# Layer-1 conditioning: column sums by one-column matmuls, reordered start of the first phase, and later placement of the compression-embedding transpose

A Trainium2 kernel in Tile, reviewed for correctness before it was run.

## The reference

~~~python
import jax
import jax.numpy as jnp
from jax import lax
import numpy as np
D_MODEL = 1024
BATCH = 1
SEQ = 256
DEPTH = 2
N_MIXERS = 2
EPS = 1e-6
A_HEADS = 16
A_GROUPS = 4
A_HEAD_DIM = 64
A_WIDTH = A_HEADS * A_HEAD_DIM
CMP_LEN = 32
CMP_STRIDE = 16
CMP_HIDDEN = 256
SLC_LEN = 64
SLC_TOP = 16
WIN = 512
Q_BLOCK = 64
A_KV_COLS = 6 * A_GROUPS * A_HEAD_DIM
A_SPLITS = (A_WIDTH, A_WIDTH + A_KV_COLS, A_WIDTH + A_KV_COLS + 3 * A_HEADS)
A_IN_COLS = 2 * A_WIDTH + A_KV_COLS + 3 * A_HEADS
B_HEADS = 8
B_QK_DIM = 128
B_V_DIM = 256
B_WIDTH = B_HEADS * B_V_DIM
B_QK_COLS = 2 * B_HEADS * B_QK_DIM
CONV_WIDTH = 4
CHUNK = 64
B_SPLITS = (B_QK_COLS, B_QK_COLS + B_WIDTH, B_QK_COLS + B_WIDTH + B_HEADS,
            B_QK_COLS + B_WIDTH + 2 * B_HEADS, B_QK_COLS + 2 * B_WIDTH + 2 * B_HEADS)
B_IN_COLS = B_QK_COLS + 3 * B_WIDTH + 2 * B_HEADS
kernel_name = 'nsa_mlstm_hybrid_block'
def rmsnorm(x, g):
    xf = x.astype(jnp.float32)
    xf = xf * lax.rsqrt(jnp.mean(xf * xf, axis=-1, keepdims=True) + EPS)
    return xf.astype(x.dtype) * g
def alibi_slopes(n):
    return jnp.asarray(2.0 ** (-8.0 * np.arange(1, n + 1) / n), jnp.float32)
def masked_probs(s, mask):
    s = jnp.where(mask, s, -jnp.inf)
    m = jnp.max(s, axis=-1, keepdims=True)
    m = jnp.where(jnp.isfinite(m), m, 0.0)
    p = jnp.exp(s - m)
    return p / jnp.maximum(jnp.sum(p, axis=-1, keepdims=True), 1e-30)
def selection_overlap(seq):
    n_cmp = seq // CMP_STRIDE - CMP_LEN // CMP_STRIDE + 1
    n_sel = seq // SLC_LEN
    c0 = np.arange(n_cmp)[:, None] * CMP_STRIDE
    s0 = np.arange(n_sel)[None, :] * SLC_LEN
    ov = np.clip(np.minimum(c0 + CMP_LEN, s0 + SLC_LEN) - np.maximum(c0, s0), 0, None)
    return jnp.asarray(ov / CMP_LEN, jnp.float32)
def compress_tokens(kv, pe, w1, b1, w2, b2):
    B, S, G, DH = kv.shape
    r = CMP_LEN // CMP_STRIDE
    n_chunk = S // CMP_STRIDE
    n_cmp = n_chunk - r + 1
    chunks = kv.reshape(B, n_chunk, CMP_STRIDE, G, DH)
    blocks = jnp.concatenate([chunks[:, i:i + n_cmp] for i in range(r)], axis=2) + pe[:, None, :]
    flat = blocks.transpose(0, 1, 3, 2, 4).reshape(B, n_cmp, G, CMP_LEN * DH)
    return jax.nn.gelu(flat @ w1 + b1) @ w2 + b2
def nsa_mixer(h, w_in, cmp_pe, cmp_w1, cmp_b1, cmp_w2, cmp_b2, w_out):
    B, S, _ = h.shape
    G, HG, DH = A_GROUPS, A_HEADS // A_GROUPS, A_HEAD_DIM
    f32 = jnp.float32
    scale = DH ** -0.5
    slopes = alibi_slopes(A_HEADS).reshape(G, HG)
    q, kv, gate_logits, z = jnp.split(h @ w_in, A_SPLITS, axis=-1)
    q = q.reshape(B, S, G, HG, DH)
    kv = kv.reshape(B, S, 6, G, DH)
    t = jnp.arange(S)
    k_cmp = compress_tokens(kv[:, :, 0], cmp_pe[0], cmp_w1[0], cmp_b1[0], cmp_w2[0], cmp_b2[0])
    v_cmp = compress_tokens(kv[:, :, 1], cmp_pe[1], cmp_w1[1], cmp_b1[1], cmp_w2[1], cmp_b2[1])
    n_cmp = k_cmp.shape[1]
    end_c = jnp.arange(n_cmp) * CMP_STRIDE + (CMP_LEN - 1)
    dist_c = (t[:, None] - end_c[None, :]).astype(f32)
    s_cmp = jnp.einsum('bsghd,bcgd->bghsc', q, k_cmp).astype(f32) * scale - slopes[:, :, None, None] * dist_c
    p_cmp = masked_probs(s_cmp, dist_c >= 0)
    o_cmp = jnp.einsum('bghsc,bcgd->bsghd', p_cmp.astype(v_cmp.dtype), v_cmp)
    n_sel = S // SLC_LEN
    n_top = min(SLC_TOP, n_sel)
    imp = jnp.einsum('bghsc,cj->bgsj', p_cmp, selection_overlap(S))
    blk = jnp.arange(n_sel)[None, :]
    cur = (t // SLC_LEN)[:, None]
    forced = (blk == 0) | (blk == cur) | (blk == cur - 1)
    score = jnp.where(forced, jnp.inf, jnp.where(blk <= cur, imp, -jnp.inf))
    _, sel_idx = lax.top_k(score, n_top)
    k_slc = kv[:, :, 2].reshape(B, n_sel, SLC_LEN, G, DH).transpose(0, 3, 1, 2, 4)
    v_slc = kv[:, :, 3].reshape(B, n_sel, SLC_LEN, G, DH).transpose(0, 3, 1, 2, 4)
    gather = jax.vmap(jax.vmap(lambda blocks, ix: blocks[ix]))
    pad = ((0, 0), (WIN, 0), (0, 0), (0, 0))
    k_win = jnp.pad(kv[:, :, 4], pad)
    v_win = jnp.pad(kv[:, :, 5], pad)
    n_qb = S // Q_BLOCK
    q_blocks = jnp.moveaxis(q.reshape(B, n_qb, Q_BLOCK, G, HG, DH), 1, 0)
    idx_blocks = jnp.moveaxis(sel_idx.reshape(B, G, n_qb, Q_BLOCK, n_top), 2, 0)
    def query_block(args):
        j, qb, ib = args
        q0 = j * Q_BLOCK
        tq = q0 + jnp.arange(Q_BLOCK)
        ks = gather(k_slc, ib)
        vs = gather(v_slc, ib)
        key_pos = ib[..., None] * SLC_LEN + jnp.arange(SLC_LEN)
        dist = (tq[None, None, :, None, None] - key_pos).astype(f32)[:, :, None]
        s = jnp.einsum('bqghd,bgqnkd->bghqnk', qb, ks).astype(f32) * scale - slopes[None, :, :, None, None, None] * dist
        p = masked_probs(s.reshape(B, G, HG, Q_BLOCK, -1), (dist >= 0).reshape(B, G, 1, Q_BLOCK, -1))
        o_s = jnp.einsum('bghqm,bgqmd->bqghd', p.astype(vs.dtype), vs.reshape(B, G, Q_BLOCK, -1, DH))
        kw = lax.dynamic_slice_in_dim(k_win, q0, WIN + Q_BLOCK, axis=1)
        vw = lax.dynamic_slice_in_dim(v_win, q0, WIN + Q_BLOCK, axis=1)
        kpos = q0 - WIN + jnp.arange(WIN + Q_BLOCK)
        dist_w = tq[:, None] - kpos[None, :]
        mask_w = (dist_w >= 0) & (dist_w < WIN) & (kpos[None, :] >= 0)
        s = jnp.einsum('bqghd,bkgd->bghqk', qb, kw).astype(f32) * scale - slopes[None, :, :, None, None] * dist_w.astype(f32)
        p = masked_probs(s, mask_w)
        o_w = jnp.einsum('bghqk,bkgd->bqghd', p.astype(vw.dtype), vw)
        return o_s, o_w
    o_slc, o_win = lax.map(query_block, (jnp.arange(n_qb), q_blocks, idx_blocks))
    o_slc = jnp.moveaxis(o_slc, 0, 1).reshape(B, S, G, HG, DH)
    o_win = jnp.moveaxis(o_win, 0, 1).reshape(B, S, G, HG, DH)
    gates = jax.nn.sigmoid(gate_logits).reshape(B, S, 3, G, HG, 1)
    o = gates[:, :, 0] * o_cmp + gates[:, :, 1] * o_slc + gates[:, :, 2] * o_win
    y = o.reshape(B, S, A_WIDTH) * jax.nn.silu(z)
    return y @ w_out
def causal_conv(x, w, b):
    C = x.shape[-1]
    y = lax.conv_general_dilated(x, w[:, None, :], window_strides=(1,), padding=[(CONV_WIDTH - 1, 0)],
                                 dimension_numbers=('NWC', 'WIO', 'NWC'), feature_group_count=C)
    return y + b
def mlstm_chunkwise(q, k, v, i_pre, log_f):
    B, H, S, DK = q.shape
    DV = v.shape[-1]
    N, L = S // CHUNK, CHUNK
    f32 = jnp.float32
    q = q.reshape(B, H, N, L, DK)
    k = k.reshape(B, H, N, L, DK)
    v = v.reshape(B, H, N, L, DV)
    i_pre = i_pre.reshape(B, H, N, L)
    b = jnp.cumsum(log_f.reshape(B, H, N, L), axis=-1)
    g = b[..., -1]
    a = g[..., None] - b + i_pre
    m_loc = jnp.max(a, axis=-1)
    w = jnp.exp(a - m_loc[..., None])
    c_loc = jnp.einsum('bhnlk,bhnlv->bhnkv', k * w[..., None], v)
    n_loc = jnp.einsum('bhnl,bhnlk->bhnk', w, k)
    def step(carry, xs):
        c_st, n_st, m_st = carry
        c_l, n_l, m_l, g_l = xs
        m_new = jnp.maximum(g_l + m_st, m_l)
        s_old = jnp.exp(g_l + m_st - m_new)
        s_new = jnp.exp(m_l - m_new)
        c_next = s_old[..., None, None] * c_st + s_new[..., None, None] * c_l
        n_next = s_old[..., None] * n_st + s_new[..., None] * n_l
        return (c_next, n_next, m_new), (c_st, n_st, m_st)
    init = (jnp.zeros((B, H, DK, DV), f32), jnp.zeros((B, H, DK), f32), jnp.zeros((B, H), f32))
    xs = (jnp.moveaxis(c_loc, 2, 0), jnp.moveaxis(n_loc, 2, 0), jnp.moveaxis(m_loc, 2, 0), jnp.moveaxis(g, 2, 0))
    _, (c_prev, n_prev, m_prev) = lax.scan(step, init, xs)
    c_prev = jnp.moveaxis(c_prev, 0, 2)
    n_prev = jnp.moveaxis(n_prev, 0, 2)
    m_prev = jnp.moveaxis(m_prev, 0, 2)
    causal = jnp.tril(jnp.ones((L, L), bool))
    log_d = jnp.where(causal, b[..., :, None] - b[..., None, :] + i_pre[..., None, :], -jnp.inf)
    m_inter = b + m_prev[..., None]
    m_j = jnp.maximum(jnp.max(log_d, axis=-1), m_inter)
    s = jnp.einsum('bhnjk,bhnsk->bhnjs', q, k) * jnp.exp(log_d - m_j[..., None])
    w_inter = jnp.exp(m_inter - m_j)
    num = jnp.einsum('bhnjs,bhnsv->bhnjv', s, v) + w_inter[..., None] * jnp.einsum('bhnjk,bhnkv->bhnjv', q, c_prev)
    den = jnp.sum(s, axis=-1) + w_inter * jnp.einsum('bhnjk,bhnk->bhnj', q, n_prev)
    h = num / jnp.maximum(jnp.abs(den), jnp.exp(-m_j))[..., None]
    return h.reshape(B, H, S, DV)
def mlstm_mixer(h, w_in, conv_w, conv_b, gate_b, head_g, w_out):
    B, S, _ = h.shape
    H, DK, DV = B_HEADS, B_QK_DIM, B_V_DIM
    f32 = jnp.float32
    qk, v, gi, gf, og, z = jnp.split(h @ w_in, B_SPLITS, axis=-1)
    qk = jax.nn.silu(causal_conv(qk, conv_w, conv_b))
    q, k = jnp.split(qk, 2, axis=-1)
    q = q.reshape(B, S, H, DK).transpose(0, 2, 1, 3).astype(f32)
    k = k.reshape(B, S, H, DK).transpose(0, 2, 1, 3).astype(f32) * (DK ** -0.5)
    v = v.reshape(B, S, H, DV).transpose(0, 2, 1, 3).astype(f32)
    i_pre = (gi + gate_b[0]).astype(f32).transpose(0, 2, 1)
    log_f = jax.nn.log_sigmoid((gf + gate_b[1]).astype(f32)).transpose(0, 2, 1)
    hh = mlstm_chunkwise(q, k, v, i_pre, log_f)
    hh = hh * lax.rsqrt(jnp.mean(hh * hh, axis=-1, keepdims=True) + EPS)
    hh = hh.transpose(0, 2, 1, 3).reshape(B, S, B_WIDTH).astype(h.dtype) * head_g
    y = jax.nn.sigmoid(og) * hh * jax.nn.silu(z)
    return y @ w_out
def setup_inputs(seed: int = 0) -> dict:
    key = jax.random.key(seed)
    ks = jax.random.split(key, 20)
    D = D_MODEL
    n_a = (DEPTH + 1) // 2
    n_b = DEPTH // 2
    def nrm(k, shape, s):
        return jax.random.normal(k, shape, jnp.float32) * s
    x = nrm(ks[0], (BATCH, SEQ, D), 1.0)
    c = nrm(ks[1], (BATCH, D), 1.0)
    ada_w = nrm(ks[2], (DEPTH, D, 3 * D), 0.3 * D ** -0.5)
    ada_b = nrm(ks[3], (DEPTH, 3 * D), 0.01)
    norm_g = 1.0 + nrm(ks[4], (DEPTH, D), 0.02)
    final_g = 1.0 + nrm(ks[5], (D,), 0.02)
    a_w_in = nrm(ks[6], (n_a, D, A_IN_COLS), D ** -0.5)
    a_cmp_pe = nrm(ks[7], (n_a, 2, CMP_LEN, A_HEAD_DIM), 0.1)
    a_cmp_w1 = nrm(ks[8], (n_a, 2, CMP_LEN * A_HEAD_DIM, CMP_HIDDEN), (CMP_LEN * A_HEAD_DIM) ** -0.5)
    a_cmp_b1 = nrm(ks[9], (n_a, 2, CMP_HIDDEN), 0.01)
    a_cmp_w2 = nrm(ks[10], (n_a, 2, CMP_HIDDEN, A_HEAD_DIM), CMP_HIDDEN ** -0.5)
    a_cmp_b2 = nrm(ks[11], (n_a, 2, A_HEAD_DIM), 0.01)
    a_w_out = nrm(ks[12], (n_a, A_WIDTH, D), A_WIDTH ** -0.5)
    b_w_in = nrm(ks[13], (n_b, D, B_IN_COLS), D ** -0.5)
    b_conv_w = nrm(ks[14], (n_b, CONV_WIDTH, B_QK_COLS), CONV_WIDTH ** -0.5)
    b_conv_b = nrm(ks[15], (n_b, B_QK_COLS), 0.01)
    b_i_bias = nrm(ks[16], (n_b, B_HEADS), 0.1)
    b_f_bias = jnp.linspace(3.0, 6.0, B_HEADS, dtype=jnp.float32)[None, :] + nrm(ks[17], (n_b, B_HEADS), 0.1)
    b_gate_b = jnp.stack([b_i_bias, b_f_bias], axis=1)
    b_head_g = 1.0 + nrm(ks[18], (n_b, B_WIDTH), 0.02)
    b_w_out = nrm(ks[19], (n_b, B_WIDTH, D), B_WIDTH ** -0.5)
    return {'x': x, 'c': c, 'ada_w': ada_w, 'ada_b': ada_b, 'norm_g': norm_g, 'final_g': final_g,
            'a_w_in': a_w_in, 'a_cmp_pe': a_cmp_pe, 'a_cmp_w1': a_cmp_w1, 'a_cmp_b1': a_cmp_b1,
            'a_cmp_w2': a_cmp_w2, 'a_cmp_b2': a_cmp_b2, 'a_w_out': a_w_out,
            'b_w_in': b_w_in, 'b_conv_w': b_conv_w, 'b_conv_b': b_conv_b, 'b_gate_b': b_gate_b,
            'b_head_g': b_head_g, 'b_w_out': b_w_out}
def reference(x, c, ada_w, ada_b, norm_g, final_g,
              a_w_in, a_cmp_pe, a_cmp_w1, a_cmp_b1, a_cmp_w2, a_cmp_b2, a_w_out,
              b_w_in, b_conv_w, b_conv_b, b_gate_b, b_head_g, b_w_out):
    for i in range(DEPTH):
        shift, scale, gate = jnp.split(c @ ada_w[i] + ada_b[i], 3, axis=-1)
        h = rmsnorm(x, norm_g[i]) * (1.0 + scale[:, None, :]) + shift[:, None, :]
        li = i // N_MIXERS
        if i % N_MIXERS == 0:
            y = nsa_mixer(h, a_w_in[li], a_cmp_pe[li], a_cmp_w1[li], a_cmp_b1[li],
                          a_cmp_w2[li], a_cmp_b2[li], a_w_out[li])
        else:
            y = mlstm_mixer(h, b_w_in[li], b_conv_w[li], b_conv_b[li], b_gate_b[li],
                            b_head_g[li], b_w_out[li])
        x = x + gate[:, None, :] * y
    return rmsnorm(x, final_g)
_drawn_inputs = setup_inputs
def setup_inputs(seed=0):
    import zlib
    import numpy as np
    out = dict(_drawn_inputs(seed))
    spreads = {}
    factors = {'ada_b': 8.0,
     'norm_g': 8.0,
     'final_g': 7.202,
     'a_cmp_pe': 7.765,
     'a_cmp_b1': 21.575,
     'a_cmp_b2': 42.338,
     'b_conv_b': 200.0,
     'b_head_g': 136.634}
    for name, (base, spread) in spreads.items():
        noise = np.random.default_rng([zlib.crc32(name.encode()), seed]).standard_normal(out[name].shape)
        drawn = base * np.exp(spread * noise) if base else spread * noise
        out[name] = jnp.asarray(drawn.astype(out[name].dtype))
    for name, factor in factors.items():
        out[name] = (out[name] * factor).astype(out[name].dtype)
    return out
~~~

## The kernel before

This version passed the check below.

Parts that the change does not touch are left out, as marked.

~~~python
import numpy as np
import concourse.bacc as bacc
import concourse.bass as bass
import concourse.tile as tile
from concourse import mybir
from concourse.bass_utils import run_bass_kernel_spmd
F32 = mybir.dt.float32
F32R = mybir.dt.float32r
BF16 = mybir.dt.bfloat16
I32 = mybir.dt.int32
AF = mybir.ActivationFunctionType
OP = mybir.AluOpType
AX = mybir.AxisListType
P = 128
SEQ = 256
D = 1024
KC = D // P
SLOPES = [float(np.float32(2.0 ** (-8.0 * h / 16))) for h in range(1, 17)]
BIG = 1e32
class Kernel:
    def __init__(self, nc, tc, t):
        self.nc, self.tc, self.t = nc, tc, t
# ... lines 23 to 26 left out
    def bank(self, i):
        return self.pp.tile([P, 512], F32, name=self.nm("bank"), tag=f"b{i}", bufs=1)
    def T(self, pool, shape, dt=F32, tag=None, bufs=1):
        tag = tag or self.nm("one")
        return pool.tile(shape, dt, name=self.nm(tag), tag=tag, bufs=bufs)
    RAW = 10
    SMALL = 20
    WBUF = 6
    def stream_init(self):
        self.queue, self.loaded, self.pos, self.rpos = [], 0, 0, 0
        self.homes, self.guests, self.guests_in = {}, {}, False
        self.raws, self.parts, self.used, self.live = {}, {}, set(), []
        self.explicit, self.spare = False, {}
        self.mpos, self.pending, self.weighted = 0, [], ()
# ... lines 41 to 45 left out
    def _room(self, n):
        if n in self.homes:
            tag, part, bufs = self.homes[n]
            before = [m for m in self.homes if m < n and self.homes[m][0] == tag]
            if bufs == 1:
                return self.guests_in and (part or self.used.issuperset(before))
        else:
            before, bufs = [m for m in range(n) if m not in self.homes], self.RAW
        return self.used.issuperset(before[: max(0, len(before) - bufs + 1)])
    def _load_one(self):
# ... lines 56 to 62 left out
        else:
            raw = self.pw.tile([P, 1024], F32, name=self.nm("raw"), tag="raw", bufs=self.RAW)
# ... lines 65 to 69 left out
        for dst, src in pieces:
            self.nc.sync.dma_start(dst(v), src)
        if self.small and self.loaded >= self.SMALL:
            self.nc.sync.dma_start(*self.small.pop(0))
        self.raws[self.loaded] = v
        self.loaded += 1
    def take_raw(self, count):
        self._load()
        out = []
        for _ in range(count):
# ... lines 80 to 83 left out
            while n >= self.loaded:
                self._load_one()
            out.append(self.raws.pop(n))
            self.used.add(n)
        return out
# ... lines 89 to 119 left out
    def part_tiles(self, m):
# ... lines 121 to 123 left out
        return [self.pw.tile([P, 1152], F32R, name=self.nm(tag), tag=tag, bufs=self.WBUF)[:, c0 : c0 + 1024] for tag in ("wh", "wl")]
    def make_hi(self, m):
        while m >= self.loaded:
            self._load_one()
        raw = self.raws.pop(m)
        if m in self.weighted:
            self.nc.vector.tensor_tensor(raw[:, 512:], raw[:, 512:], self.gate1[:, 512:], op=OP.mult)
# ... lines 131 to 143 left out
        for v, src in views:
            self.nc.scalar.activation(v(hi), src, AF.Copy)
        return m, hi, lo, views
    def make_lo(self, m, hi, lo, views):
# ... lines 148 to 154 left out
        self._load()
        self.pending.append(self.make_hi(self.mpos))
        self.mpos += 1
    def lo_next(self):
        self.make_lo(*self.pending.pop(0))
        self._load()
    def split_next(self):
        self.hi_next()
        self.lo_next()
    def rsqrt(self, pool, v, n):
        nc = self.nc
        y = self.T(pool, [P, 8], tag="rs_y", bufs=2)[:, :n]
        a = self.T(pool, [P, 8], tag="rs_a", bufs=2)[:, :n]
        nc.vector.tensor_tensor(y.bitcast(I32), v.bitcast(I32), self.int1[:, :n], op=OP.logical_shift_right)
        nc.vector.tensor_tensor(y.bitcast(I32), y.bitcast(I32), self.intm[:, :n], op=OP.bitwise_xor)
        nc.vector.tensor_scalar(y, y, 1.8352579509690352e-20, None, op0=OP.mult)
        for _ in range(3):
            nc.vector.scalar_tensor_tensor(a, y, -0.5, v, op0=OP.mult, op1=OP.mult)
            nc.vector.tensor_tensor(a, a, y, op=OP.mult)
            nc.vector.scalar_tensor_tensor(y, a, 1.5, y, op0=OP.add, op1=OP.mult)
        return y
    def rms_rsqrt(self, ss, n, bias=None):
        nc, pc = self.nc, self.pc
        bias = self.eps if bias is None else bias
        S = lambda tag: self.T(pc, [P, 2], tag=tag, bufs=2)[:, :n]
        s, v, y, a = S("rq_s"), S("rq_v"), S("rq_y"), S("rq_a")
        nc.scalar.activation(s, ss, AF.Sqrt, scale=1.0 / D, bias=bias)
        nc.vector.tensor_scalar(v, ss, 1.0 / D, bias, op0=OP.mult, op1=OP.add)
        nc.vector.reciprocal(y, s)
        nc.vector.tensor_tensor(a, y, y, op=OP.mult)
        nc.vector.scalar_tensor_tensor(a, a, -0.5, v, op0=OP.mult, op1=OP.mult)
        nc.vector.scalar_tensor_tensor(y, a, 1.5, y, op0=OP.add, op1=OP.mult)
        return y
    def ada_rows(self, bank, raws, n=512, blocks=None):
        nc = self.nc
        w = int(raws[0].shape[2])
        per = int(raws[0].shape[1])
        for b in blocks or range(n // w):
            for k in range(2):
                for j in range(4):
                    kc = j + 4 * k
                    nc.tensor.matmul(
                        bank[32 * j : 32 * j + 32, b * w : b * w + w], self.crep[:, kc], raws[(b * KC + kc) // per][:, kc % per],
                        start=(k == 0), stop=(k == 1), tile_position=(0, 32 * j),
                    )
    def build(self):
        nc, tc = self.nc, self.tc
        with (
            tc.tile_pool(name="pc", bufs=1) as self.pc,
            tc.tile_pool(name="pw", bufs=1) as self.pw,
            tc.tile_pool(name="pp", bufs=1, space=bass.MemoryType.PSUM) as self.pp,
        ):
            with tc.tile_pool(name="p1", bufs=1) as self.p1:
                self.setup()
                self.layer1()
            with tc.tile_pool(name="p2", bufs=1) as self.p2:
                self.layer2()
    def warm(self, n, i=7):
        b = self.bank(i)
        for _ in range(n):
            self.nc.tensor.matmul(b, self.still[:, 0:P], self.still, start=True, stop=True)
    def setup(self):
        nc, t, pc = self.nc, self.t, self.pc
        self.x = self.T(pc, [P, 2, D])
        self.hbuf = self.T(pc, [P, 2 * KC * SEQ + 80], F32R)
        self.h_views(0)
        xr = t["x"][0].rearrange("(a p) d -> p a d", p=P)
        row = lambda ap: ap.rearrange("(a p) -> a p", p=P)
        prc = self.T(self.p1, [32, P])
        nc.sync.dma_start(prc[0:8], row(t["c"][0]))
        nc.scalar.dma_start(prc[8:16], row(t["norm_g"][0]))
        nc.scalar.dma_start(prc[16:32], row(t["ada_b"][0, 0:2048]))
        for a in range(2):
            nc.sync.dma_start(self.x[:, a], xr[:, a])
        prab = self.T(self.p1, [P, 256], tag="prab")
        prm, pre = prab[:120, 0:P], prab[:33, P:256]
        nc.sync.dma_start(pre[0:32], t["a_cmp_pe"][0].rearrange("j (u r) d -> (j u) (r d)", r=2))
        nc.sync.dma_start(pre[32:33].rearrange("o (j d) -> o j d", j=2), t["a_cmp_b2"][0, 0:1].unsqueeze(1).to_broadcast([1, 2, 64]))
        g = nc.gpsimd
        still = self.still = self.T(self.p1, [P, 512], BF16, tag="y32", bufs=2)
        nc.vector.memset(still, 0.0)
        self.warm(9)
        self.eps = self.T(pc, [P, 1])
        g.memset(self.eps, 1e-6)
        self.ident = self.T(pc, [P, P])
        g.memset(self.ident, 0.0)
        g.affine_select(self.ident, self.ident, pattern=[[-1, P]], compare_op=OP.not_equal, fill=1.0, base=0, channel_multiplier=1)
        self.sel = self.T(pc, [P, P])
        g.memset(self.sel, 0.0)
        for j in range(4):
            g.memset(self.sel[32 * j : 32 * j + 1], 1.0)
        early = self.T(self.p1, [P, 1024], tag="early")
        self.b1bc = early[:, 0:256]
        self.b2v = self.T(self.p1, [P, 64])
        self.w2k = early[:, 256:512].rearrange("p (a j d) -> p a j d", a=2, j=2)
        self.w2v = self.T(self.p1, [P, 2, 64])
        self.bif = self.T(pc, [8, 2])
        for j in range(2):
            g.dma_start(self.bif[:, j : j + 1], t["b_gate_b"][0, j].rearrange("(h o) -> h o", o=1))
        self.int1 = self.T(pc, [P, 8], I32)
        self.intm = self.T(pc, [P, 8], I32)
        g.memset(self.int1, 1)
        g.memset(self.intm, 0x7FFFFFFF)
        self.dm = self.T(self.p1, [P, 4, SEQ])
        for j in range(4):
            g.iota(self.dm[:, j], pattern=[[-1, SEQ]], base=P, channel_multiplier=1, allow_small_or_imprecise_dtypes=True)
            if j:
                g.tensor_scalar(self.dm[:, j], self.dm[:, j], 4.0 ** -j, None, op0=OP.mult)
            g.affine_select(self.dm[:, j], self.dm[:, j], pattern=[[-1, SEQ]], compare_op=OP.is_ge, fill=BIG, base=P, channel_multiplier=1)
        self.dc = early[:, 512:1024].rearrange("p (a i g s) -> p a i g s", a=2, i=4, g=4)
        for a in range(2):
# ... lines 266 to 276 left out
        g.tensor_copy(self.mask, m32)
        g.tensor_copy(self.identb, self.ident)
        nc.vector.tensor_copy(self.selh, self.ident[:, 32:40])
        nc.vector.tensor_copy(self.selh[0:8], self.ident[0:8, 0:8])
        self.slc = self.T(self.p1, [P, 4])
        for i in range(4):
            g.memset(self.slc[:, i : i + 1], SLOPES[i])
        self.prc, self.prm, self.pre = prc, prm, pre
    def small_loads(self):
        nc, t = self.nc, self.t
# ... lines 287 to 293 left out
        for j in range(2):
            self.small.append((self.b1bc[64 * j : 64 * j + 64], t["a_cmp_b1"][0, j].partition_broadcast(64)))
        self.small.append((self.b2v, t["a_cmp_b2"][0, 1].partition_broadcast(P)))
        for n, w in enumerate((self.w2k[:, 1], self.w2v)):
            self.small.append((w, t["a_cmp_w2"][0, n].rearrange("(p a) d -> p a d", a=2)))
# ... lines 299 to 301 left out
    def layer1(self):
        nc, t, pc, p1 = self.nc, self.t, self.pc, self.p1
        ident = self.ident
        self.stream_init()
        win = t["a_w_in"][0]
# ... lines 307 to 323 left out
        winr = win.rearrange("(k p) m -> p k m", p=P)
        def cols_block(k0, kn, c0, n):
            self.add("s", [P, kn, n], (lambda v: v, winr[:, k0 : k0 + kn, c0 : c0 + n]))
        def hidden(u):
            for j in range(2):
# ... lines 329 to 345 left out
    def first_phase(self, place):
        nc, pc, p1, ident = self.nc, self.pc, self.p1, self.ident
        self.explicit = True
        bt = self.bank(6)
        nc.tensor.transpose(bt[:, 0:32], self.prc, ident[:32, :32])
        self.warm(6)
        pca = self.pca = self.T(pc, [P, 96])
        nc.vector.tensor_copy(pca[:, 0:32], bt[:, 0:32])
        self.crep = self.T(pc, [P, KC, 32])
        nc.vector.tensor_copy(self.crep, pca[:, 0:8].unsqueeze(2).to_broadcast([P, 8, 32]))
        nc.vector.tensor_scalar(pca[:, 24:32], pca[:, 24:32], 1.0, None, op0=OP.add)
        xT = self.T(p1, [P, KC, SEQ], tag="xT")
        ss = self.T(p1, [P, 56], tag="ss2")[:, 0:2]
# ... lines 359 to 370 left out
        r = self.rms_rsqrt(ss, 2)
        for cs in (slice(0, P), slice(P, D)):
            nc.vector.tensor_scalar(xn[1][:, cs], self.x[:, 1, cs], r[:, 1:2], None, op0=OP.mult)
            nc.scalar.activation(xn[0][:, cs], self.x[:, 0, cs], AF.Copy, scale=r[:, 0:1])
        def rows():
            bank = self.bank(7)
            self.ada_rows(bank, self.take_raw(4))
            A = self.T(pc, [P, 512], tag="adaA", bufs=2)
            nc.vector.tensor_copy(A, bank)
            return A
        def columns(kk, A):
            cols = self.ada_sums(A, 8, 16, 24, kk, 7, "cols", 2)
            return [(cols[:, n : n + 1], cols[:, 2 + n : 3 + n]) for n in range(2)]
        def modulate(kk, cols):
            sh, sc = cols
            nc.vector.tensor_scalar(self.hh[:, kk], xT[:, kk], sc, sh, op0=OP.mult, op1=OP.add)
            h32 = self.T(p1, [P, SEQ], tag="y32", bufs=2)
            nc.scalar.activation(h32, xT[:, kk], AF.Identity, bias=sh, scale=sc)
            return h32
        def rest(kk, h32):
            nc.vector.tensor_sub(self.hl[:, kk], h32, self.hh[:, kk].bitcast(F32))
        def transposed(kc, n, b):
            b = b.rearrange("p (k m) -> p k m", k=n)
            for k in range(n):
                for a in range(2):
                    nc.tensor.transpose(b[:, k, a * P : a * P + P], xn[a][:, (kc + k) * P : (kc + k) * P + P], ident)
            return xT[:, kc : kc + n], b
        def proj(kk):
            for n, c0 in ((8, 0), (6, 4)) if kk < KC - 1 else ((6, 4), (8, 0)):
                wh, wl = self.take()
                order = [*range(0, n, 2), *range(1, n, 2)] if kk == 0 and n == 8 else range(n)
                for m in range(3):
                    for ch in order:
                        out = acc[c0 + ch // 2][:, (ch % 2) * 256 : (ch % 2) * 256 + 256]
                        w, h = ((wh, self.hh), (wl, self.hh), (wh, self.hl))[m]
                        nc.tensor.matmul(out, w[:, ch * P : ch * P + P], h[:, kk], start=(kk == 0 and m == 0 and ch % 2 == 0), stop=(kk == 7 and m == 2), skip_group_check=True)
                        yield
        bank, raws = self.bank(7), self.take_raw(4)
        A = self.T(pc, [P, 512], tag="adaA", bufs=2)
        sums = self.T(pc, [P, 4], tag="cols", bufs=4)
        def turned(cb, k0, k1):
            for k in range(k0, k1):
                nc.tensor.transpose(cb[:, k * P : k * P + P], A[:, k * P : k * P + P], ident)
        def summed(cb, k0, k1):
            cs = slice(k0 * P, k1 * P)
            rows = cb[:, cs].rearrange("p (k j r) -> p k j r", j=4, r=32)[:, :, :, 0]
            nc.vector.tensor_reduce(sums[:, k0:k1], rows, axis=AX.X, op=OP.add)
            if k0 == 0:
                nc.vector.tensor_tensor(sums[:, 0:2], sums[:, 0:2], pca[:, 16:18], op=OP.add)
            else:
                n = k0 - 2
                nc.vector.scalar_tensor_tensor(sums[:, k0:k1], sums[:, k0:k1], pca[:, 24 + n : 25 + n], pca[:, 8 + n : 9 + n], op0=OP.add, op1=OP.mult)
        self.ada_rows(bank, raws, 512, (0,))
        nc.tensor.transpose(bt[:, 32:65], self.pre, ident[:33, :33])
        copies = [transposed(2 * k, 2, self.bank(k)) for k in range(4)]
        self.guests_in = True
        nc.vector.tensor_copy(pca[:, 32:65], bt[:, 32:65])
        nc.vector.tensor_copy(A[:, 0:256], bank[:, 0:256])
        for k in range(2):
            nc.vector.tensor_copy(*copies[k])
            nc.scalar.activation(*copies[2 + k], AF.Copy)
        cb = self.bank(6)
        turned(cb, 0, 2)
        summed(cb, 0, 2)
        self.warm(2, 5)
        self.ada_rows(bank, raws, 512, (1,))
        m, hi, lo, views = self.make_hi(place[0][0])
        nc.vector.tensor_copy(A[:, 256:384], bank[:, 256:384])
        turned(cb, 2, 3)
        summed(cb, 2, 3)
        h32 = modulate(0, (sums[:, 0:1], sums[:, 2:3]))
        self.make_lo(m, hi, lo, views)
        rest(0, h32)
        nc.vector.tensor_copy(A[:, 384:512], bank[:, 384:512])
        self.make(place[0][1])
        cols = [(sums[:, 1:2], sums[:, 3:4])]
        acc = self.acc = [self.bank(i) for i in range(7)]
        when = {1: (28, 33), 3: (20, 26), 5: (14, 20), **{kk: (None, 22) for kk in (0, 2, 4, 6)}}
        for kk in range(KC):
            for n, _ in enumerate(proj(kk)):
                if (kk, n) == (0, 20):
                    b7 = self.bank(7)
                    turned(b7, 3, 4)
                    summed(b7, 3, 4)
                if kk < KC - 1:
                    start, end = when[kk]
                    if n == start:
                        A = rows()
                    elif n == (10 if kk else 18):
                        parts = self.make_hi(place[kk + 1][0])
                    elif n == end:
                        if start:
                            cols = columns(kk + 1, A)
                        h32 = modulate(kk + 1, cols.pop(0))
                        self.make_lo(*parts)
                        rest(kk + 1, h32)
                        self.make(place[kk + 1][1])
                elif not n:
                    self.mpos = max(place[kk]) + 1
                    self.split_next()
                elif n == 17:
                    self.evac_cmp(acc[4:6])
    def evac_cmp(self, accs):
        nc, p1 = self.nc, self.p1
        self.E, self.F = [], {}
        for n, acc in enumerate(accs):
            E = self.T(p1, [P, 4, 17, 8], tag="tz", bufs=2)
            self.E.append(E)
            nc.vector.memset(E[:, :, 16], 0.0)
            src = acc.rearrange("p (c x r) -> p c r x", c=2, r=2)
            for half in range(2):
                for par in range(2):
                    dst = E[64 * par : 64 * par + 64, half::2, 0:16].rearrange("p c s u -> p c (s u)")
                    nc.scalar.activation(dst, src[64 * half : 64 * half + 64, :, par], AF.Copy)
            self.embed(n, 0, nc.vector)
        for n in range(2):
            self.embed(n, 1, nc.gpsimd)
        for j in range(2):
            nc.gpsimd.tensor_copy(self.w2k[:, 0, j], self.w2k[:, 1, 0])
        nc.gpsimd.tensor_copy(self.w2k[:, 1, 0], self.w2k[:, 1, 1])
    def embed(self, n, o, eng):
        F = self.F[n, o] = self.T(self.p1, [P, 8, 4, 16], tag="PT", bufs=4)
        pe = self.pca[:, 32 + 16 * n + 8 * o : 40 + 16 * n + 8 * o]
        eng.tensor_tensor(F.rearrange("p u g s -> p g s u"), self.E[n][:, :, o : 16 + o], pe.unsqueeze(1).unsqueeze(1).to_broadcast([P, 4, 16, 8]), op=OP.add)
    def dup_split(self, K, br, acc):
        nc = self.nc
        KH, KL = K
        src = [acc[64 * half : 64 * half + 64].rearrange("p (c k) -> p c k", c=2) for half in range(2)]
        sl = lambda t, h, half: t[64 * h : 64 * h + 64, half::2, br * SEQ : br * SEQ + SEQ]
        for half in range(2):
            nc.scalar.activation(sl(KH, half, half), src[half], AF.Copy)
        for half in range(2):
            nc.vector.tensor_sub(sl(KL, half, half), src[half], sl(KH, half, half).bitcast(F32))
        def again(K, half):
            return sl(K, 1 - half, half), sl(K, half, half).bitcast(F32)
        def high():
            for half in range(2):
                nc.scalar.activation(*again(KH, half), AF.Copy)
        def low():
            for half in range(2):
                nc.vector.tensor_copy(*again(KL, half))
        return high, low
    def gemm_tok(self, out, wh, wl, kk, a, first, last):
        nc = self.nc
        sl = slice(a * P, a * P + P)
        nc.tensor.matmul(out, self.hh[:, kk, sl], wh, start=first, stop=False, skip_group_check=True)
        nc.tensor.matmul(out, self.hh[:, kk, sl], wl, start=False, stop=False, skip_group_check=True)
        nc.tensor.matmul(out, self.hl[:, kk, sl], wh, start=False, stop=last, skip_group_check=True)
    def nsa(self, acc):
        nc, t, p1, pc, ident = self.nc, self.t, self.p1, self.pc, self.ident
        KH = self.KH = self.T(p1, [P, 4, 512], F32R, tag="KH")
        KL = self.KL = self.T(p1, [P, 4, 512], F32R, tag="KL")
        V = self.V = [self.T(p1, [P, 2, SEQ]) for _ in range(2)]
        G = self.G = self.T(p1, [P, 2, 48])
        self.gate0, self.cols1 = self.T(pc, [P, D], tag="gate"), []
        Q = self.Q = []
        self.st, self.PT, self.f, self.zb = {}, {}, {}, {}
        def queries(i):
# ... lines 529 to 536 left out
            for lo, src, hi in parts:
                nc.scalar.activation(hi, src, AF.Copy, scale=sc)
            for lo, src, hi in parts:
                nc.vector.scalar_tensor_tensor(lo, src, sc, hi.bitcast(F32), op0=OP.mult, op1=OP.subtract)
# ... lines 541 to 547 left out
        def ws_block(b, k):
            wh, wl = self.take()
            for ch in range(2):
                for k4 in range(4):
                    sl = slice(k4 * 256 + ch * P, k4 * 256 + ch * P + P)
                    self.gemm_ws(b[:, ch * 256 : ch * 256 + 256], wh[:, sl], wl[:, sl], 4 * k + k4, first=(k == 0 and k4 == 0 and ch == 0), last=(k == 1 and k4 == 3))
        def vg_block(n):
            wh, wl = self.take()
            for a in range(2):
                for k in range(3 if n < 2 else 2):
                    sl = slice(k * 304, k * 304 + 304)
                    self.gemm_tok(bg[a][:, 0:304], wh[:, sl], wl[:, sl], 3 * n + k, a, first=(n + k == 0), last=(3 * n + k == 7))
        def vs_block(b, k):
            wh, wl = self.take()
            for a in range(2):
                for k4 in range(4):
                    sl = slice(k4 * 256, k4 * 256 + 256)
                    self.gemm_tok(b[:, a * 256 : a * 256 + 256], wh[:, sl], wl[:, sl], 4 * k + k4, a, first=(k == 0 and k4 == 0 and a == 0), last=(k == 1 and k4 == 3))
        high0, low0 = self.dup_split((KH, KL), 0, acc[6])
        self.split_next()
        self.split_next()
        b7 = self.bank(7)
        ws_block(b7, 0)
        queries(0)
        hidden(0)
        self.split_next()
        queries(1)
        ws_block(b7, 1)
        high0()
        high1, low1 = self.dup_split((KH, KL), 1, b7)
        self.split_next()
        low0()
# ... lines 580 to 592 left out
        for a in range(2):
            nc.scalar.activation(V[1][:, a], bg[a][:, 0:256], AF.Copy)
            nc.scalar.activation(G[:, a], bg[a][:, 256:304], AF.Tanh, scale=0.5)
        nc.vector.tensor_scalar(G, G, 1.0, 0.25, op0=OP.add, op1=OP.mult)
        b7 = self.bank(7)
        vs_block(b7, 0)
        self.hi_next()
        self.lo_next()
# ... lines 601 to 611 left out
        self.hi_next()
        vs_block(b7, 1)
        nc.scalar.activation(V[0].rearrange("p a k -> p (a k)"), b7, AF.Copy)
        nc.vector.scalar_tensor_tensor(h1, h2, 1.0, h1, op0=OP.add, op1=OP.mult)
        self.lo_next()
# ... lines 617 to 622 left out
        for k in range(2):
            nc.tensor.transpose(b[:, k * P : k * P + P], h1.rearrange("p (m k) -> p k m", k=2)[:, k], ident)
        hk = self.T(p1, [P, 2, 64])
        hv = self.T(p1, [P, 2, 2, 64])
        bv = b[:, 0:256].rearrange("p (k j m) -> p k j m", k=2, j=2)
        nc.vector.tensor_copy(hk, bv[:, :, 0])
        nc.vector.tensor_copy(hv, bv[:, :, 1].unsqueeze(2).to_broadcast([P, 2, 2, 64]))
        self.T_pair(0, 1)
        self.go(z, 12)
# ... lines 632 to 635 left out
        for k in range(2):
            nc.tensor.matmul(kb[:, 64:128], hv[:, k].rearrange("p d m -> p (d m)"), self.w2v[:, k], start=(k == 0), stop=(k == 1), skip_group_check=True)
        nc.tensor.transpose(kb[:, 128:248], self.prm, ident[:120, :120])
        kc = self.T(p1, [P, 4, 32])
        nc.gpsimd.memset(kc, 0.0)
        nc.vector.tensor_scalar(kc[:, :, 0:16], kb[:, 0:64].rearrange("p (g s) -> p g s", g=4), 0.5, self.pca[:, 64:65], op0=OP.mult, op1=OP.add)
        v32 = self.T(p1, [P, P], tag="m32")[:, 0:64]
        nc.vector.scalar_tensor_tensor(v32, kb[:, 64:128], 0.5, self.b2v, op0=OP.mult, op1=OP.add)
        Vc = self.Vc = [self.T(p1, [P, 256], F32R, tag=tag).rearrange("p (g d) -> p g d", g=4) for tag in ("prab", "Vl")]
        vm = self.T(p1, [P, SEQ], tag="y32", bufs=2).rearrange("p (g d) -> p g d", g=4)
        nc.vector.tensor_tensor(vm, v32.unsqueeze(1).to_broadcast([P, 4, 64]), self.gmask.unsqueeze(2).to_broadcast([P, 4, 64]), op=OP.mult)
        nc.scalar.activation(Vc[0], vm, AF.Copy)
        nc.vector.tensor_sub(Vc[1], vm, Vc[0].bitcast(F32))
        self.go(z, 4)
        self.z_tanh(0)
        self.z_out(0)
        pcb = self.pcb = self.T(pc, [P, 96])
        nc.scalar.activation(pcb[:, 0:80], kb[:, 152:232], AF.Copy)
        nc.scalar.activation(pcb[:, 80:96], kb[:, 232:248], AF.Copy, scale=0.5)
        nc.vector.tensor_copy(self.pca[:, 65:89], kb[:, 128:152])
        nc.vector.tensor_scalar(self.pca[:, 81:89], self.pca[:, 81:89], 1.0, None, op0=OP.add)
        St = [self.T(p1, [P, 2, SEQ], tag="y32", bufs=2) for _ in range(2)]
        def cmp_scores(i2):
# ... lines 659 to 850 left out
    def gate_steps(self, n, bi, b2=None):
# ... lines 852 to 856 left out
        A = self.T(self.pc, [P, 512], tag="adaA", bufs=2)
# ... lines 858 to 865 left out
    def cols_steps(self, s, bi):
# ... lines 867 to 871 left out
        A = self.T(self.pc, [P, 512], tag="adaA", bufs=2)
# ... lines 873 to 876 left out
    def S(self, n):
        nc, p1 = self.nc, self.p1
        i, gp = n // 2, n % 2
        Q, KH, KL = self.Q[i], self.KH, self.KL
# ... lines 881 to 965 left out
    def stream_rest(self):
# ... lines 967 to 1008 left out
        self.weighted = range(len(self.queue) - 4, len(self.queue))
    def wo_stream(self, wo, k0, k1):
        for k in range(k0, k1):
            self.add("t", [P, 1024], (lambda v: v, wo[k * P : k * P + P]))
# ... lines 1013 to 1036 left out
    def gate_rows(self, l, n, out, bi):
# ... lines 1038 to 1043 left out
        A = self.T(self.pc, [P, 512], tag="adaA", bufs=2)
# ... lines 1045 to 1048 left out
        nc.vector.tensor_copy(out[:, 512 * n : 512 * n + 512], bank)
    def out_proj(self, pieces, ends, N, parts, rows, pin=False):
        nc = self.nc
        def mm(k, wh, wl, a, c0, c1, out, pin=False):
# ... lines 1053 to 1093 left out
    def turn(self):
# ... lines 1095 to 1107 left out
        held = {}
        def last(a, half, ks):
            for k in ks:
                self.out_mm(k, *held[k], a, *pieces[a][half])
# ... lines 1112 to 1145 left out
        def rest(a, k4):
            ks, sl = slice(4 * k4, 4 * k4 + 4), slice(a * P, a * P + P)
            nc.vector.tensor_sub(self.hl[:, ks, sl], h32[a, k4][1], self.hh[:, ks, sl].bitcast(F32))
        def products(out, blocks, a, n, ms=range(3)):
            per = 1024 // n
            for m in ms:
# ... lines 1152 to 1181 left out
        A = self.T(pc, [P, 512], tag="adaA", bufs=2)
# ... lines 1183 to 1219 left out
        GT = self.T(pc, [P, 2, 16])
# ... lines 1221 to 1253 left out
    def layer2(self):
# ... lines 1255 to 1258 left out
        V = self.T(p2, [P, 2, 8, 258], F32R, tag="V")
        VL = [self.T(p2, [P, 2, 258], F32R, tag=f"num{h}") for h in range(8)]
        NUM = {}
# ... lines 1262 to 1290 left out
        GF = self.T(p2, [P, 2, 2, 8])
# ... lines 1292 to 1319 left out
        DT = self.T(p2, [P, 8, 384], tag="DT")
# ... lines 1321 to 1333 left out
        for a in range(2):
            nc.tensor.transpose(b[:, 8 * a : 8 * a + 8], M[:, a * P : a * P + P], ident[:8, :8])
        nc.vector.tensor_copy(GF[:, 1].rearrange("p a h -> p (a h)"), b[:, 0:16])
        QK = self.T(p2, [P, 16, SEQ], tag="QK")
# ... lines 1338 to 1351 left out
        def head(h):
# ... lines 1353 to 1359 left out
            pl = self.T(p2, [P, 384], F32R, tag="pl", bufs=2)
            nc.scalar.activation(ph, pt, AF.Copy)
            nc.vector.tensor_sub(pl, pt, ph.bitcast(F32))
            n0, n1 = self.bank(4 + 2 * (h % 2)), self.bank(5 + 2 * (h % 2))
# ... lines 1364 to 1374 left out
        def factor(b4):
            hs = slice(4 * b4, 4 * b4 + 4)
            S = lambda tag: self.T(p2, [P, 2, 4], tag=tag, bufs=2)
            dn, v = S("dn"), S("fv")
# ... lines 1379 to 1414 left out
        def y_unit(h, y):
            b = self.bank(6)
            for c in range(2):
                for a in range(2):
                    nc.tensor.transpose(b[:, c * SEQ + a * P : c * SEQ + a * P + P], y[:, a, 256 * (h % 2) + c * P : 256 * (h % 2) + c * P + P], ident)
            for c in range(2):
                nc.scalar.activation(yh[:, 2 * h + c], b[:, c * SEQ : c * SEQ + SEQ], AF.Copy, scale=pcb[:, 80 + 2 * h + c : 81 + 2 * h + c])
            for c in range(2):
                k = 2 * h + c
# ... lines 1424 to 1440 left out
        pieces = [[(512 * half, 512 * half + 512, self.bank(2 * a + half)) for half in range(2)] for a in range(2)]
        rows = lambda k: (yh[:, k], yl[:, k])
        def wide_bs():
            return [self.bank(4 + a) for a in range(2)]
        def project(parts, ends=None):
            for a, c0, c1, out in self.out_proj(pieces, ends, 16, parts, rows, True):
                if c0 == 0:
                    v, part = self.eps, None
                cs, n = slice(c0, c1), c1 - c0
                xs = self.x[:, a, cs]
                self.residual(p2, None if c0 else self.gate1, a, c0, c1, out)
                if part:
# ... lines 1453 to 1458 left out
                else:
                    nc.scalar.activation(out, xs, AF.Square, accum_out=ss[:, 0:1])
                    if not a or not c0:
                        nc.vector.tensor_tensor(xo[:, a, cs], xs, finalg[:, cs], op=OP.mult)
                if c1 < D:
                    part = ss[:, 0:1], ss[:, 1:2]
# ... lines 1465 to 1469 left out
                if a:
                    quarter = lambda v, q: v.rearrange("p (h q d) -> p h q d", h=2, q=2)[:, :, q]
                    for q, dma in ((0, nc.sync), (1, nc.scalar)):
                        v = slice(256 * q, 256 * q + 256)
                        w = slice(512 + 256 * q, 768 + 256 * q)
                        nc.scalar.activation(xo[:, a, v], xo[:, a, v], AF.Copy, scale=r)
                        nc.vector.scalar_tensor_tensor(xo[:, a, w], self.x[:, a, w], r, finalg[:, w], op0=OP.mult, op1=OP.mult)
                        dma.dma_start(quarter(o, q), quarter(xo[:, a], q))
                else:
                    for os in (slice(0, 512), slice(512, D)):
                        nc.scalar.activation(xo[:, a, os], xo[:, a, os], AF.Copy, scale=r)
                        nc.sync.dma_start(o[:, os], xo[:, a, os])
        self.gate1 = self.T(pc, [P, D], tag="gate")
        ones = self.T(p2, [P, P], F32R)
# ... lines 1484 to 1503 left out
            ys[n] = z_post(n, tg, bs)
            if n == 2:
                y = ys.pop(1)
                for h in range(2, 4):
                    y_unit(h, y)
                project(range(0, 4))
        y = ys.pop(3)
        for h in range(6, 8):
            y_unit(h, y)
        project(range(8, 12))
        for a in range(2):
            self.residual(p2, self.gate1, a, *pieces[a][1])
        ends = [pieces[0][0], (512, 1024, self.bank(4))], [pieces[1][0], (512, 768, self.bank(5)[:, 0:256]), (768, 1024, self.bank(7)[:, 0:256])]
        with self.tc.manual_schedule(engines={mybir.EngineType.DVE, mybir.EngineType.Activation}):
            project(range(12, 16), ends)
    def gemm_ws(self, out, wh, wl, kk, first, last, skip=True):
        nc = self.nc
        nc.tensor.matmul(out, wh, self.hh[:, kk], start=first, stop=False, skip_group_check=skip)
        nc.tensor.matmul(out, wh, self.hl[:, kk], start=False, stop=False, skip_group_check=skip)
        nc.tensor.matmul(out, wl, self.hh[:, kk], start=False, stop=last, skip_group_check=skip)
    def ada_cols(self, raws, g0, b0, s0, s, bi, tag, w):
        nc, pca = self.nc, self.pca
        n = 2 * w * P
        bank = self.bank(bi)
        self.ada_rows(bank, raws, n)
        A = self.T(self.pc, [P, 512], tag="adaA", bufs=2)
        nc.vector.tensor_copy(A[:, :n], bank[:, :n])
        return self.ada_sums(A, g0, b0, s0, s, bi, tag, w)
    def ada_sums(self, A, g0, b0, s0, s, bi, tag, w, full=False):
        nc, pca = self.nc, self.pca
        n = 2 * w * P
        bank = self.bank(bi)
        for k in range(2 * w):
            nc.tensor.transpose(bank[:, k * P : k * P + P], A[:, k * P : k * P + P], self.ident)
        cols = self.T(self.pc, [P, 4], tag=tag, bufs=4)[:, : 2 * w]
        rows = bank[:, :n].rearrange("p (k j) -> p k j", j=P) if full else bank[:, :n].rearrange("p (k j r) -> p k j r", j=4, r=32)[:, :, :, 0]
        nc.vector.tensor_reduce(cols, rows, axis=AX.X, op=OP.add)
        both = cols.rearrange("p (b k) -> p b k", b=2)
        nc.vector.tensor_tensor(both, both, pca[:, b0 : b0 + 16].rearrange("p (b k) -> p b k", b=2)[:, :, s : s + w], op=OP.add)
        nc.vector.tensor_tensor(cols[:, w : 2 * w], cols[:, w : 2 * w], pca[:, g0 + s : g0 + s + w], op=OP.mult)
        return cols
def build(nc, tc, arrays):
    t = {}
    for name, a in arrays.items():
        t[name] = nc.dram_tensor("in_" + name, a.shape, F32, kind="ExternalInput").ap()
    t["out"] = nc.dram_tensor("out", (1, SEQ, D), F32, kind="ExternalOutput").ap()
    Kernel(nc, tc, t).build()
def kernel(**inputs):
    arrays = {k: np.ascontiguousarray(v) for k, v in inputs.items()}
    nc = bacc.Bacc("TRN2", target_bir_lowering=False, num_devices=1, dynamic_dma_scratch_size=4096)
    with tile.TileContext(nc, schedule_with_timeline_sim=True) as tc:
        build(nc, tc, arrays)
    r = run_bass_kernel_spmd(nc, [{"in_" + k: v for k, v in arrays.items()}], core_ids=[0])
    return r.results[0]["out"]
~~~

## The change

The change shortens the path from the first conditioning weights to the first modulated activations. The four partial rows that `ada_rows` leaves on partitions 0, 32, 64 and 96 are now summed and turned into a column by one matmul against `self.sel[:, 0:1]`, which replaces a 128-column transpose followed by a VectorE reduction. The second half of `ada_rows` is split by `ks` so that the transposes of x fill the waits on PE. The small embedding table `pre` leaves the critical start, and its transpose moves into the first projection pass, on bank 7.

~~~diff
--- before.py
+++ after.py
@@ -184,14 +184,14 @@
         nc.vector.tensor_tensor(a, y, y, op=OP.mult)
         nc.vector.scalar_tensor_tensor(a, a, -0.5, v, op0=OP.mult, op1=OP.mult)
         nc.vector.scalar_tensor_tensor(y, a, 1.5, y, op0=OP.add, op1=OP.mult)
         return y
-    def ada_rows(self, bank, raws, n=512, blocks=None):
+    def ada_rows(self, bank, raws, n=512, blocks=None, ks=range(2)):
         nc = self.nc
         w = int(raws[0].shape[2])
         per = int(raws[0].shape[1])
         for b in blocks or range(n // w):
-            for k in range(2):
+            for k in ks:
                 for j in range(4):
                     kc = j + 4 * k
                     nc.tensor.matmul(
                         bank[32 * j : 32 * j + 32, b * w : b * w + w], self.crep[:, kc], raws[(b * KC + kc) // per][:, kc % per],
@@ -227,10 +227,8 @@
         for a in range(2):
             nc.sync.dma_start(self.x[:, a], xr[:, a])
         prab = self.T(self.p1, [P, 256], tag="prab")
         prm, pre = prab[:120, 0:P], prab[:33, P:256]
-        nc.sync.dma_start(pre[0:32], t["a_cmp_pe"][0].rearrange("j (u r) d -> (j u) (r d)", r=2))
-        nc.sync.dma_start(pre[32:33].rearrange("o (j d) -> o j d", j=2), t["a_cmp_b2"][0, 0:1].unsqueeze(1).to_broadcast([1, 2, 64]))
         g = nc.gpsimd
         still = self.still = self.T(self.p1, [P, 512], BF16, tag="y32", bufs=2)
         nc.vector.memset(still, 0.0)
         self.warm(9)
@@ -409,37 +407,35 @@
         A = self.T(pc, [P, 512], tag="adaA", bufs=2)
         sums = self.T(pc, [P, 4], tag="cols", bufs=4)
         def turned(cb, k0, k1):
             for k in range(k0, k1):
-                nc.tensor.transpose(cb[:, k * P : k * P + P], A[:, k * P : k * P + P], ident)
+                nc.tensor.matmul(cb[:, 64 + k : 65 + k], A[:, k * P : k * P + P], self.sel[:, 0:1], start=True, stop=True, skip_group_check=True)
         def summed(cb, k0, k1):
-            cs = slice(k0 * P, k1 * P)
-            rows = cb[:, cs].rearrange("p (k j r) -> p k j r", j=4, r=32)[:, :, :, 0]
-            nc.vector.tensor_reduce(sums[:, k0:k1], rows, axis=AX.X, op=OP.add)
             if k0 == 0:
-                nc.vector.tensor_tensor(sums[:, 0:2], sums[:, 0:2], pca[:, 16:18], op=OP.add)
+                nc.vector.tensor_tensor(sums[:, 0:2], cb[:, 64:66], pca[:, 16:18], op=OP.add)
             else:
                 n = k0 - 2
-                nc.vector.scalar_tensor_tensor(sums[:, k0:k1], sums[:, k0:k1], pca[:, 24 + n : 25 + n], pca[:, 8 + n : 9 + n], op0=OP.add, op1=OP.mult)
+                nc.vector.scalar_tensor_tensor(sums[:, k0:k1], cb[:, 64 + k0 : 64 + k1], pca[:, 24 + n : 25 + n], pca[:, 8 + n : 9 + n], op0=OP.add, op1=OP.mult)
         self.ada_rows(bank, raws, 512, (0,))
-        nc.tensor.transpose(bt[:, 32:65], self.pre, ident[:33, :33])
-        copies = [transposed(2 * k, 2, self.bank(k)) for k in range(4)]
-        self.guests_in = True
-        nc.vector.tensor_copy(pca[:, 32:65], bt[:, 32:65])
+        copies = [transposed(2 * k, 2, self.bank(k)) for k in range(2)]
         nc.vector.tensor_copy(A[:, 0:256], bank[:, 0:256])
         for k in range(2):
             nc.vector.tensor_copy(*copies[k])
-            nc.scalar.activation(*copies[2 + k], AF.Copy)
+        self.ada_rows(bank, raws, 512, (1,), (0,))
         cb = self.bank(6)
         turned(cb, 0, 2)
         summed(cb, 0, 2)
-        self.warm(2, 5)
-        self.ada_rows(bank, raws, 512, (1,))
+        copies = [transposed(4, 2, self.bank(4))]
+        nc.scalar.activation(*copies[0], AF.Copy)
+        self.ada_rows(bank, raws, 512, (1,), (1,))
+        copies = [transposed(6, 2, self.bank(5))]
+        self.guests_in = True
         m, hi, lo, views = self.make_hi(place[0][0])
         nc.vector.tensor_copy(A[:, 256:384], bank[:, 256:384])
         turned(cb, 2, 3)
         summed(cb, 2, 3)
         h32 = modulate(0, (sums[:, 0:1], sums[:, 2:3]))
+        nc.scalar.activation(*copies[0], AF.Copy)
         self.make_lo(m, hi, lo, views)
         rest(0, h32)
         nc.vector.tensor_copy(A[:, 384:512], bank[:, 384:512])
         self.make(place[0][1])
@@ -450,9 +446,11 @@
             for n, _ in enumerate(proj(kk)):
                 if (kk, n) == (0, 20):
                     b7 = self.bank(7)
                     turned(b7, 3, 4)
+                    nc.tensor.transpose(b7[:, 0:33], self.pre, ident[:33, :33])
                     summed(b7, 3, 4)
+                    nc.scalar.activation(pca[:, 32:65], b7[:, 0:33], AF.Copy)
                 if kk < KC - 1:
                     start, end = when[kk]
                     if n == start:
                         A = rows()
@@ -1533,14 +1531,12 @@
         nc, pca = self.nc, self.pca
         n = 2 * w * P
         bank = self.bank(bi)
         for k in range(2 * w):
-            nc.tensor.transpose(bank[:, k * P : k * P + P], A[:, k * P : k * P + P], self.ident)
+            nc.tensor.matmul(bank[:, k : k + 1], A[:, k * P : k * P + P], self.sel[:, 0:1], start=True, stop=True, skip_group_check=True)
         cols = self.T(self.pc, [P, 4], tag=tag, bufs=4)[:, : 2 * w]
-        rows = bank[:, :n].rearrange("p (k j) -> p k j", j=P) if full else bank[:, :n].rearrange("p (k j r) -> p k j r", j=4, r=32)[:, :, :, 0]
-        nc.vector.tensor_reduce(cols, rows, axis=AX.X, op=OP.add)
-        both = cols.rearrange("p (b k) -> p b k", b=2)
-        nc.vector.tensor_tensor(both, both, pca[:, b0 : b0 + 16].rearrange("p (b k) -> p b k", b=2)[:, :, s : s + w], op=OP.add)
+        both = [v.rearrange("p (b k) -> p b k", b=2) for v in (cols, bank[:, : 2 * w])]
+        nc.vector.tensor_tensor(both[0], both[1], pca[:, b0 : b0 + 16].rearrange("p (b k) -> p b k", b=2)[:, :, s : s + w], op=OP.add)
         nc.vector.tensor_tensor(cols[:, w : 2 * w], cols[:, w : 2 * w], pca[:, g0 + s : g0 + s + w], op=OP.mult)
         return cols
 def build(nc, tc, arrays):
     t = {}
~~~

## The check

The check is the build for the chip, then a run in the instruction-level simulator with its race detector on. The run must end, and the outputs must be finite and agree with the reference within bounds. The ways it can end:

A. it passes
B. a data race: two accesses to the same memory (SBUF, PSUM or DRAM) that nothing orders, a PSUM bank conflict among them
C. a semaphore race: a wait that different increments can meet, or an increment or clear that is not ordered with a wait and can change what the wait sees
D. deadlock or hang: instructions wait on each other for ever, whether the build finds the cycle, the simulator stops, or the run times out
E. NaN or inf turns up in an output or on the way
F. wrong values: finite, but they differ from the reference by more than the check allows
G. a read of memory that was never written or still holds another tile's data, or an access out of bounds
H. the build refuses the kernel: no space, an operand or instruction that the hardware rules do not allow, or a check of the builder such as low-precision accumulation
I. the chip stops the program with an error

## The review, before the run

Least trusted place: the tile view `pre`, that is `prab[:33, P:256]`.

**Who writes `pre`.** Before, two loads in `setup` filled it: `nc.sync.dma_start(pre[0:32], t["a_cmp_pe"]...)` and `nc.sync.dma_start(pre[32:33]..., t["a_cmp_b2"]...)`. Both are deleted. The change still reads all 33 rows: `nc.tensor.transpose(b7[:, 0:33], self.pre, ident[:33, :33])`.

The loads could have moved into an elided part such as `small_loads`, but the hunk offsets rule that out. The offset is 0 up to old line 227, then −2 up to 409, −4 up to 450, and −2 up to 1533. Each step equals the size of a visible hunk, so no load was added elsewhere. An existing second load in unseen code would have made the old pair redundant, which is unlikely.

Writes to `prm` touch columns 0:128 of the same tile and do not cover columns 128:256. Those writes are expected to come from the `small` list, which only starts popping at `self.loaded >= self.SMALL`, with SMALL = 20. By `(kk, n) == (0, 20)` only 4 conditioning raws and 2 weight pieces have been consumed. The transpose may therefore be the first access to the whole `prab` tile, before it has a slot.

In either case PE reads bytes that nothing wrote. If the build lets it through, they are NaN in the simulator. They would go through `pca[:, 32:65]` into `embed`, and through `pca[:, 64:65]` into `kc`.

**One-column sums.** `self.sel` is 1.0 on partitions 0, 32, 64, 96 and 0 elsewhere. So `A[:, k*P:...]` as stationary times `sel[:, 0:1]` gives [128, 1], the sum of those four rows. That is what the strided reduction computed. Both operands are F32, and `sel` is set in `setup`. Safe.

**PSUM bits.** Each `start=True` column clears written-bits over the bank but keeps the data, as the Trainium skill's "PSUM — Partial Sum Buffer" states. `cb[:, 64:66]` survives the later start for column 66. `b7[:, 67:68]` survives the transpose into `b7[:, 0:33]`. Safe.

**Split `ada_rows`.** Block 1 runs `ks=(0,)` with start, then `ks=(1,)` without. Between them PE writes only banks 6 and 4, so nothing clears bank 7's bits. `tensor_copy(A[:, 0:256], bank[:, 0:256])` precedes block 1 in the code, and bank tracking orders it. Safe.

**Arithmetic in `summed`.** For k0 = 2 the operands are `cb[:, 66:67]`, `pca[:, 24:25]` and `pca[:, 8:9]`. For k0 = 3 they are `b7[:, 67:68]`, `pca[:, 25:26]` and `pca[:, 9:10]`. These match the old formula, with one PSUM input per instruction. `cols.pop(0)` is used at n = 22, after n = 20. Safe.

**Transposes of x.** Chunks 0–3 use banks 0 and 1, chunks 4–5 bank 4, and chunks 6–7 bank 5. All four copies into `xT` are issued, and the last is long before `modulate(6)`. `guests_in = True` comes after the last read of `xn`. The `acc` banks are taken afterwards and wait on these reads. Safe.

**Bank 7 reuse.** The readers of `b7` are `summed` and the ACT copy. `rows()` at kk = 1 takes the next bank-7 tile and waits for both. Safe.

**`ada_sums(..., full=...)`.** `full` is now ignored. The old path summed all 128 rows when it was set, and `sel` sums four. If an elided caller passes `full=True` with dense partial sums in A, its columns become wrong. This is a second doubt, but it would show later than the unwritten read.

Semaphores are all generated, and no manual wait changes. No new SBUF tile is added.

The main uncertainty is how the fault is reported: as a read of unwritten memory, or as the NaN it produces.

A 5%, B 2%, C 1%, D 3%, E 22%, F 4%, G 59%, H 3%, I 1%.

Forecast: G.

## The result

The version produced NaN or inf.

~~~text
NonfiniteError: bank_98_378 has 4224 nan elements, 100%
~~~

## The repair

A later version passed the same check. Against the failing version:

~~~diff
--- before.py
+++ after.py
@@ -243,18 +243,20 @@
             g.memset(self.sel[32 * j : 32 * j + 1], 1.0)
         early = self.T(self.p1, [P, 1024], tag="early")
         self.b1bc = early[:, 0:256]
         self.b2v = self.T(self.p1, [P, 64])
         self.w2k = early[:, 256:512].rearrange("p (a j d) -> p a j d", a=2, j=2)
         self.w2v = self.T(self.p1, [P, 2, 64])
         self.bif = self.T(pc, [8, 2])
         for j in range(2):
             g.dma_start(self.bif[:, j : j + 1], t["b_gate_b"][0, j].rearrange("(h o) -> h o", o=1))
+        g.dma_start(pre[0:32], t["a_cmp_pe"][0].rearrange("j (u r) d -> (j u) (r d)", r=2))
+        g.dma_start(pre[32:33].rearrange("o (j d) -> o j d", j=2), t["a_cmp_b2"][0, 0:1].unsqueeze(1).to_broadcast([1, 2, 64]))
         self.int1 = self.T(pc, [P, 8], I32)
         self.intm = self.T(pc, [P, 8], I32)
         g.memset(self.int1, 1)
         g.memset(self.intm, 0x7FFFFFFF)
         self.dm = self.T(self.p1, [P, 4, SEQ])
         for j in range(4):
             g.iota(self.dm[:, j], pattern=[[-1, SEQ]], base=P, channel_multiplier=1, allow_small_or_imprecise_dtypes=True)
             if j:
                 g.tensor_scalar(self.dm[:, j], self.dm[:, j], 4.0 ** -j, None, op0=OP.mult)
~~~

## Why

**The fault.** The change deletes the only two printed writers of the view `pre` in `setup`: `nc.sync.dma_start(pre[0:32], t["a_cmp_pe"]...)` and `nc.sync.dma_start(pre[32:33]..., t["a_cmp_b2"]...)`. The diff adds no replacement. Its hunk offsets move only by the sizes of the printed hunks, so no load was added elsewhere.

The reader stays and moves. The transpose that used to go into `bt[:, 32:65]` is now `nc.tensor.transpose(b7[:, 0:33], self.pre, ident[:33, :33])` at `(kk, n) == (0, 20)`.

`pre` is `prab[:33, P:256]`, which is 33 partitions by 128 columns. The other view of the tile, `prm = prab[:120, 0:P]`, covers columns 0 to 127. Writes through it never reach columns 128 to 255.

**How the message comes about.** The simulator fills memory that was never written with NaN. PE reads `pre` and writes a [128, 33] result to `b7`, a tile made by `bank()` and so named "bank". That is 128 × 33 = 4224 elements, the exact count in `bank_98_378 has 4224 nan elements, 100%`. In the printed code only this transpose writes a bank with that shape.

The simulator also refuses reads of bytes that still belong to an earlier tile, but that refusal did not fire. The NaN showed in the output of the reading instruction. Had the run gone on, the copy `nc.scalar.activation(pca[:, 32:65], b7[:, 0:33], AF.Copy)` would have carried it to `embed` and, through `self.pca[:, 64:65]`, to `kc`.

**The repair.** It adds two lines in `setup`, directly after the `self.bif` loads:
- `g.dma_start(pre[0:32], ...)` writes 32 rows. The source of 2 × 32 × 64 is regrouped to 32 × 128.
- `g.dma_start(pre[32:33]..., ...)` writes row 32 with 64 values repeated twice, so 128 columns.

Together they write all 33 × 128 elements, and Tile orders the transpose after them. The sources and destinations are the same as in the deleted lines, so the intended values are back. This is a cure and does not merely silence the check.

The move from the `nc.sync` queue to the GpSimd queue is not what cures it. What matters is that `pre` is written. Putting the loads back on `nc.sync` should also work (not run).

Nothing else differs between the failing and the passing version. The one-column matmuls against `self.sel[:, 0:1]`, the `ks` split of `ada_rows`, the rearranged transposes of x and the now unused `full` argument are all in the version that passed. None of them had a part in the fault.

**What is not settled.** Whether the fully NaN output shows by itself that every element of `pre` was NaN is not settled here. If the transpose is computed as a product with the identity, one NaN row would be enough. The deleted loads cover all rows, so the explanation does not depend on this. Whether anything had written the `prm` half of `prab` before the transpose is also not shown.

## On a chip

The code shows that it would do harm: nothing printed writes `pre` before the transpose, so the chip would use whatever bytes lie there as the positional embedding and the key bias of the compression branch. The NaN itself is the simulator's fill for unwritten memory, and nothing shown says what SBUF would hold or that the chip would report an error.

## The review in hindsight

The review named the cause but chose G (59%) over E (22%). The deciding step was right: it saw both loads deleted, the read kept, and the hunk offsets leaving no room for a replacement.

The choice of letter went wrong: it put G over E. Unwritten memory is filled with NaN. Nothing printed shows an earlier tile in the columns of `pre`. The first visible sign here was NaN in `b7[:, 0:33]`.

One supporting step was also weak: "only 4 conditioning raws and 2 weight pieces have been consumed". The gate is `self.loaded >= self.SMALL`, which counts loads issued. Loads run ahead of consumption, up to what `_room` allows. The count was also one short: at n == 18 of the first pass `parts = self.make_hi(place[kk + 1][0])` has already taken a third piece. The suggestion that the transpose might come before `prab` has a slot rested on that count.

## What to carry to other kernels

When a change moves a consumer later and deletes an early load, look for the line that now fills the buffer, and check that it covers the whole slice read. A write through another view of the same tile does not help where the two views do not overlap, as with `prm` and `pre` here. In this simulator never-written memory is NaN, so a lost load can appear as NaN in the output of a PE transpose that reads it, as here. Matching the element count in the message to an output shape, here 128 × 33, can help to find that instruction.
